# A change to a kernel

A Trainium2 kernel in Tile. Each change is traced through the code before it is run; then its result is given, and at the end why.

## The inputs

From the reference program:

~~~python
D_MODEL = 1024
BATCH = 1
SEQ = 128
DEPTH = 2
DEC_BATCH = 1
DEC_SEQ = 512
PAST_LEN = 128
GRID_W = 64
N_EVEN = (DEPTH + 1) // 2
N_ODD = DEPTH // 2
MIX_A = D_MODEL // 2
A_GROUP = 16
A_GROUPS = MIX_A // A_GROUP
S5_N = 64
MIX_B = D_MODEL - MIX_A
NA_HEADS = 8
NA_HD = MIX_B // NA_HEADS
NA_KH = 8
NA_KW = 16
QBLK = 128
DN_HEADS = 8
DN_DK = D_MODEL // DN_HEADS
DN_DV = D_MODEL // DN_HEADS
DN_CONV = 5
DN_CHUNK = 64
D_FF = 4 * D_MODEL
EPS = 1e-6
kernel_name = "hybrid_s5_natten_gdn_diffusion_step"
~~~

The reference program's inputs, by name, type and shape:

~~~text
x_prompt: float32 [1, 128, 1024]
x_sample: float32 [1, 512, 1024]
c: float32 [1, 1024]
cache_na_k: float32 [1, 1, 128, 8, 64]
cache_na_v: float32 [1, 1, 128, 8, 64]
state_s5_re: float32 [1, 1, 2, 32, 64]
state_s5_im: float32 [1, 1, 2, 32, 64]
state_dn: float32 [1, 1, 2, 8, 128, 128]
c_ctx: float32 [1024]
norm_mix_g: float32 [2, 1024]
norm_ff_g: float32 [2, 1024]
w_mod: float32 [2, 1024, 6144]
b_mod: float32 [2, 6144]
w_ff1: float32 [2, 1024, 4096]
w_ff2: float32 [2, 4096, 1024]
w_in_e: float32 [1, 1024, 2048]
w_out_e: float32 [1, 1024, 1024]
s5_lam_re: float32 [1, 2, 32, 64]
s5_lam_im: float32 [1, 2, 32, 64]
s5_log_dt: float32 [1, 2, 32]
s5_b_re: float32 [1, 2, 32, 64, 16]
s5_b_im: float32 [1, 2, 32, 64, 16]
s5_c_re: float32 [1, 2, 32, 16, 64]
s5_c_im: float32 [1, 2, 32, 16, 64]
s5_d: float32 [1, 512]
s5_w_glu: float32 [1, 512, 512]
s5_b_glu: float32 [1, 512]
na_rpb: float32 [1, 8, 15, 31]
w_in_o: float32 [1, 1024, 4128]
dn_conv_w: float32 [1, 5, 3072]
dn_a_log: float32 [1, 2, 8]
dn_dt_bias: float32 [1, 2, 8]
dn_norm_g: float32 [1, 128]
w_out_o: float32 [1, 1024, 1024]
final_norm_g: float32 [1024]
~~~

## The kernel

This version passes the check below. Parts that the changes do not touch are left out, as marked.

~~~python
import contextlib
import math
import numpy as np
import concourse.bacc as bacc
import concourse.bass as bass
import concourse.tile as tile
from concourse import mybir
from concourse.bass_utils import run_bass_kernel_spmd
F32 = mybir.dt.float32
F32R = mybir.dt.float32r
I32 = mybir.dt.int32
AF = mybir.ActivationFunctionType
# ... lines 13 to 16 left out
T = 640
HB = 320
EPS = 1e-6
NEG = -1e30
MAGIC = 12582912.0
HALVES = (slice(0, 320), slice(320, 640))
PARTS = (((slice(0, 128), 0), (slice(128, 320), 1)), ((slice(320, 640), 1),))
def _blk(w):
    k, n = w.shape
    return np.ascontiguousarray(w.reshape(k // 128, 128, n // 128, 128).transpose(2, 1, 0, 3))
def _blk256(w):
    k, n = w.shape
# ... lines 29 to 32 left out
def layout(i):
# ... lines 34 to 61 left out
    cw = np.concatenate(cols)
    ab = np.zeros((1024, 128), f)
    for n, s in enumerate((4096, 4104, 4112, 4120)):
        ab[:, 32 * n:32 * n + 8] = wo[:, s:s + 8]
    o["wino"] = np.concatenate([_blk(ab), _blk(wo[:, cw]), _blk(wo[:, 3072:4096])], 0)
    o["wouto"] = _blk(i["w_out_o"][0])
    o["convw"] = np.ascontiguousarray(i["dn_conv_w"][0][:, cw].reshape(5, 24, 128).transpose(2, 1, 0))
# ... lines 69 to 92 left out
    dd = np.zeros((4, 32, 4, 2), f)
    dd[:, :16] = d.transpose(2, 3, 0, 1)
    o["s5d"] = np.ascontiguousarray(dd.reshape(128, 8))
# ... lines 96 to 99 left out
    bias = np.full((8, 3, 128, 256), NEG, f)
    for kind, (c0, k0) in enumerate(((0, 0), (16, 8), (48, 32))):
# ... lines 102 to 107 left out
        bias[:, kind][:, ok] = rpb[:, dr[ok], dc[ok]]
    o["nab"] = np.ascontiguousarray(bias.reshape(4, 2, 3, 128, 256).transpose(0, 3, 2, 1, 4))
    o["ckT"] = np.ascontiguousarray(i["cache_na_k"][0, 0].reshape(128, 4, 128).transpose(2, 1, 0))
    o["cv"] = np.ascontiguousarray(i["cache_na_v"][0, 0].reshape(128, 512))
    cst = np.zeros((128, 128 + 128 + 128 + 16 + 4 + 128), f)
    cst[:, :128] = np.eye(128)
    jj, ii = np.meshgrid(np.arange(128), np.arange(128), indexing="ij")
    cst[:, 128:256] = np.where(jj <= ii, 0, NEG)
    cst[:, 256:384] = np.where(jj >= ii, 0, NEG)
    cst[:, 384:400] = np.tile(np.concatenate([np.eye(16), np.zeros((16, 16))]), (4, 1))
    cst[:64, 400] = -1.0
    cst[64:, 400] = 1.0
    cst[:, 402:404] = 1.0
    cst[:, 404:532] = np.kron(np.eye(4), np.tril(np.ones((32, 32))))
    o["cst"] = cst
# ... lines 123 to 125 left out
class Build:
    def __init__(self, tc, A, O, dbg=None):
        self.tc, self.nc, self.A, self.O, self.dbg = tc, tc.nc, A, O, dbg
    def ap(self, t, offset, ap):
        return bass.AP(tensor=t.tensor, offset=t.offset + offset, ap=[list(x) for x in ap])
    def ps(self, tag):
        return self.psum.tile([128, 512], F32, name=tag, tag=tag, bufs=2)
    def tl(self, shape, tag, dt=F32, bufs=None):
        P = self.PA if tag in ("ct", "rt", "L", "s5tmp") else self.P
        return P.tile(shape, dt, name=tag, tag=tag, bufs=bufs or self.BUFS.get(tag, 1))
# ... lines 136 to 152 left out
    def weight(self, src, kt=8, j=0):
        nc = self.nc
        raw = self.wp.tile([128, 8, 128], F32, name="raw", tag="raw", bufs=2)
        P, th, tl, bufs = (self.wp, "whi", "wlo", 2) if j < 2 else (self.WX, *(self.WT or (f"whix{j}", f"wlox{j}", 1)))
        hi = P.tile([128, 8, 128], F32R, name="whi", tag=th, bufs=bufs)
        lo = P.tile([128, 8, 128], F32R, name="wlo", tag=tl, bufs=bufs)
        nc.sync.dma_start(out=raw[:, :kt], in_=src)
# ... lines 160 to 163 left out
    def mm_step(self, w, rhs, h, k, kt, p, n, c0=0):
# ... lines 165 to 167 left out
        s = slice(c0 + h * n, c0 + h * n + n)
# ... lines 169 to 171 left out
    def gemm(self, srcs, rhs, evac, kt=8, lead=1, tail=1, mid=None, after=None, n=HB, tags=("pg",)):
        M = len(srcs)
# ... lines 174 to 178 left out
        for i, (m, g) in enumerate(groups):
            ws = [self.weight(s, kt, j) for j, s in enumerate(srcs[m:m + g])]
            for h in range(2):
                done = 0
                if i == 0 and h == 0:
                    done = lead
                    ps = [bank() for _ in ws[:lead]]
                    for k in range(kt):
                        for w, p in zip(ws, ps):
                            self.mm_step(w, rhs, h, k, kt, p, n)
                    for j, p in enumerate(ps):
# ... lines 190 to 192 left out
                for j, w in list(enumerate(ws))[done:]:
# ... lines 194 to 202 left out
    def mod_setup(self):
# ... lines 204 to 206 left out
        th = self.cp.tile([128, 8, 2], F32, name="cth")
        nc.scalar.activation(th, ct, AF.Tanh, scale=0.5)
        nc.vector.scalar_tensor_tensor(th, th, 1.0, ct, op0=ALU.add, op1=ALU.mult)
        self.sc = self.cp.tile([128, 8, 32], F32, name="scond")
        nc.vector.memset(self.sc, 0.0)
        nc.vector.tensor_scalar(self.sc[:, :, 0:2], th, 0.5, None, op0=ALU.mult)
# ... lines 213 to 219 left out
    def mod_load(self, l, nb, kh, P, tag=None):
# ... lines 221 to 227 left out
    def mod_half(self, l, nb, kh, P, tag="pc", row=None, dst=None):
# ... lines 229 to 238 left out
        if kh == 1:
# ... lines 240 to 250 left out
            nc.vector.tensor_tensor(self.mod[l][:, 2 * nb:2 * nb + 2] if dst is None else dst, tmp,
                                    self.bm[:, l, 2 * nb:2 * nb + 2].unsqueeze(2).to_broadcast([128, 2, 2]),
                                    op=ALU.add)
    def mod_list(self, l, c0, c1):
        return [(l, nb, kh) for nb in range(c0 * 4, c1 * 4) for kh in range(2)]
    def mod_scale(self, l, chunk, ni, name):
        nc = self.nc
        a = self.cp.tile([128, 8, 2], F32, name=name)
        nc.vector.scalar_tensor_tensor(a, self.mod[l][:, chunk * 8:chunk * 8 + 8], 1.0,
                                       self.ng[:, ni].unsqueeze(2).to_broadcast([128, 8, 2]),
# ... lines 261 to 274 left out
    def rstd_bcast(self, st, tag="pc"):
        nc = self.nc
        ps = self.ps(tag)
        tiles = (0, 128, 192)
        for i, t0 in enumerate(tiles):
# ... lines 280 to 284 left out
        for i in (2, 1, 0):
            nc.tensor.transpose(bc[:, tiles[i]:tiles[i] + 128], y[:, i:i + 1].to_broadcast([128, 128]), self.ident)
        return bc
    def norm_step(self, h, k, x, bc, a, sh, dst, first=False):
# ... lines 289 to 291 left out
        for s, cond in PARTS[h]:
            ls = slice(s.start - h * HB, s.stop - h * HB)
            nc.vector.scalar_tensor_tensor(f[:, ls], x[:, s], a[:, cond:cond + 1], bc[:, ls], op0=ALU.mult, op1=ALU.mult)
            b = sh[:, cond:cond + 1]
            nc.scalar.activation(hi[:, s], f[:, ls], AF.Identity, bias=b)
            if (k % 2 == 0):
                nc.vector.scalar_tensor_tensor(lo[:, s], f[:, ls], b, hi[:, s], op0=ALU.add, op1=ALU.subtract)
            else:
                nc.scalar.activation(f[:, ls], f[:, ls], AF.Identity, bias=b)
# ... lines 301 to 308 left out
    def start(self, x, dst, P):
# ... lines 310 to 329 left out
        for i, pair in enumerate(pairs):
# ... lines 331 to 335 left out
            nc.vector.scalar_tensor_tensor(md[1], md[1], 1.0, self.ng[:, 0, 2 * i:2 * i + 2].unsqueeze(2).to_broadcast([128, 2, 2]),
                                           op0=ALU.add, op1=ALU.mult)
            for k in (2 * i, 2 * i + 1):
                for h in range(2):
                    self.norm_step(h, k, x[k], bcs[h], md[1][:, k % 2], md[0][:, k % 2], dst[k], True)
                for j, w in enumerate(ws):
# ... lines 342 to 356 left out
    def residual(self, x, l, chunk, m, h, p, st):
        nc = self.nc
        for s, cond in PARTS[h]:
            ls = slice(s.start - h * HB, s.stop - h * HB)
# ... lines 361 to 364 left out
    def quarters(self, hn, pool, tpool):
        nc = self.nc
        V = nc.vector
        AD, SU = ALU.add, ALU.subtract
        Ts = [[tpool.tile([128, 4, HB], F32R, name=f"T{i}{n}") for n in "hl"] for i in range(1, 4)]
        a, b = HALVES
        def split(f, hi, lo):
# ... lines 372 to 381 left out
        for k in range(4):
# ... lines 383 to 391 left out
            split(f, Ts[0][0][:, k], Ts[0][1][:, k])
            f, g = diff(q(B2, b), q(B1, b), True)
            split(f, Ts[2][0][:, k], Ts[2][1][:, k])
            V.tensor_tensor(g, f, B1[0][:, a], op=AD)
            V.tensor_tensor(g, g, B1[1][:, a], op=AD)
            split(g, Ts[1][0][:, k], Ts[1][1][:, k])
            yield Ts
        for k in range(4):
            f = diff((Ts[1][0][:, k], Ts[1][1][:, k]), (hn[4 + k][0][:, a], hn[4 + k][1][:, a]))
            split(f, hn[k][0][:, b], hn[k][1][:, b])
        yield Ts
    def seven(self, srcs, hn, Ts, evac, pool, after):
        nc = self.nc
        V = nc.vector
        AD, SU = ALU.add, ALU.subtract
# ... lines 407 to 421 left out
        def prep(i, j):
# ... lines 423 to 433 left out
            src = (A11, S2, A12, A21, S1, A22, S2)[j]
# ... lines 435 to 437 left out
            nc.scalar.activation(t[:, 0:4], src, AF.Copy)
            (V if j % 2 else nc.gpsimd).tensor_tensor(t[:, 4:8], src, t[:, 0:4], op=SU)
# ... lines 440 to 449 left out
        for o, (i, j) in enumerate(order):
# ... lines 451 to 484 left out
    def mlp(self, l, x, hn, st_next, pool, fillers, norm=None, between=(), last=None, tpool=None):
# ... lines 486 to 493 left out
        for q in range(4):
            def split(m, h, sq):
# ... lines 496 to 498 left out
            def ev1(m, h, p):
# ... lines 500 to 502 left out
                split(m, h, p)
            def ev7(m, h, r, p):
                nc.scalar.activation(r, r, AF.Relu)
                nc.scalar.activation(p, r, AF.Square)
                split(m, h, p)
# ... lines 508 to 533 left out
        for m, t in zip(between[2:], [f"T{i}{n}" for i in range(1, 4) for n in "hl"]):
# ... lines 535 to 541 left out
    def s5_params(self, P, sm, ring):
        nc, A = self.nc, self.A
        V = nc.vector
# ... lines 545 to 563 left out
        M, AD, SU = ALU.mult, ALU.add, ALU.subtract
# ... lines 565 to 581 left out
        for n, pl in enumerate((ring, ring, P, P)):
# ... lines 583 to 585 left out
        sgn = self.cst[:, 400:401]
# ... lines 587 to 624 left out
        bx = lambda a: a.unsqueeze(2).to_broadcast([128, 64, 16])
# ... lines 626 to 633 left out
        V.tensor_tensor(Bb2, bc[1], bx(qr), op=M)
        V.tensor_tensor(tmp, bc[0], bx(qis), op=M)
        V.tensor_tensor(Bb2, Bb2, tmp, op=SU)
        V.tensor_scalar(Bb2, Bb2, sgn, None, op0=M)
        nc.gpsimd.tensor_scalar(bc[2], bc[2], sgn, -1.0, op0=M, op1=M)
        self.Bb1, self.Bb2, self.C1, self.C2 = Bb1, Bb2, bc[2], bc[3]
        pr, pi = (P.tile([128, T], F32, name=n)[:, :576].rearrange("p (a b) -> p a b", b=9) for n in ("pwr", "pwi"))
        wk = ring.tile([128, 4, 32, 4], F32, name="pw", tag="mraw", bufs=16)
        w1, w2 = wk[:, 0], wk[:, 1]
        for d in range(2):
            ps = slice(32 * d, 32 * d + 32)
            def rg(a, b):
                return slice(a, b + 1) if d == 0 else slice(8 - b, 8 - a + 1)
# ... lines 647 to 650 left out
            V.tensor_copy(w(pr, 1, 1), lbr[:, ps].unsqueeze(2))
            V.tensor_copy(w(pi, 1, 1), lbi[:, ps].unsqueeze(2))
            for n in (1, 2, 4):
                xr, xi = w(pr, 1, n), w(pi, 1, n)
                yr = w(pr, n, n).to_broadcast([128, 32, n])
                yi = w(pi, n, n).to_broadcast([128, 32, n])
# ... lines 657 to 663 left out
        self.pr, self.pi = pr, pi
# ... lines 665 to 677 left out
        for d in range(2):
            for n, a in enumerate((c8, s8)):
                nc.gpsimd.tensor_copy(e[64 * d:64 * d + 64, n, :, 1:2], a[64 * d:64 * d + 64, 32 * d:32 * d + 32].unsqueeze(2))
        self.turns(e[:, 0], e[:, 1], 1, 8, wk[:, 2], wk[:, 3], nc.gpsimd)
    def s5_unit(self, b, d, P, U, tb):
        nc = self.nc
        V = nc.vector
        G = nc.gpsimd
        M, AD, SU = ALU.mult, ALU.add, ALU.subtract
        p0 = d * 32 + b * 8
        ps = slice(p0, p0 + 8)
        bc4 = lambda a, ax, sh: a.unsqueeze(ax).to_broadcast(sh)
        sh = [128, 8, 8, 16]
        ks = slice(0, 8) if d == 0 else slice(1, 9)
# ... lines 692 to 709 left out
        V.tensor_tensor(ct, ct, t2, op=SU)
# ... lines 711 to 722 left out
        V.tensor_copy(W[:, :, ex:ex + 1], self.s5x0[:, ps].unsqueeze(2))
# ... lines 724 to 729 left out
        sgn = self.cst[:, 400:401]
        def swap(src, name):
            o = self.tl([128, 8, 82], "s5g")
            nc.sync.dma_start(out=o[0:64], in_=src[64:128])
            nc.sync.dma_start(out=o[64:128], in_=src[0:64])
            return o
        def rotate(src, op, out):
            sw = swap(src, "sw")
            m = self.tl([128, 8, 82], "s5g")
            for so, c_, s_, w_, m_ in zip(segs(src), tab(tb[:, 0]), tab(tb[:, 1]), segs(sw), segs(m)):
# ... lines 740 to 745 left out
        nc.scalar.activation(d0, self.s5rho[:, ps].unsqueeze(2).to_broadcast([128, 8, 82]), AF.Copy)
# ... lines 747 to 758 left out
        V.tensor_copy(self.s5fin[:, p0:p0 + 8].unsqueeze(2), Sv[:, :, fin:fin + 1])
        return ct, S
    def turns(self, c, s, n0, n1, w1, w2, eng):
        M, AD, SU = ALU.mult, ALU.add, ALU.subtract
        n = n0
        while n < n1:
            xr, xi = c[:, :, 1:n + 1], s[:, :, 1:n + 1]
            yr = c[:, :, n:n + 1].to_broadcast(list(xr.shape))
            yi = s[:, :, n:n + 1].to_broadcast(list(xr.shape))
# ... lines 768 to 799 left out
    def s5_taps(self, b, P, ct):
        nc = self.nc
        V = nc.vector
        kk = P.tile([128, 2, 15, 16], F32, name="kk")
        pk = []
        for d in range(2):
            p = self.ps("pb")
            pk.append(p[:, :256].rearrange("p (r k q) -> p r k q", r=2, q=16))
            ks = slice(0, 8) if d == 0 else slice(1, 9)
# ... lines 809 to 817 left out
        for r in range(2):
            V.scalar_tensor_tensor(kk[:, r, 7], self.cst[:, 384:400], self.s5d[:, 2 * b + r:2 * b + r + 1],
# ... lines 820 to 830 left out
    def s5_back(self, b, P, U, ct, S, L):
        nc = self.nc
        V = nc.vector
# ... lines 834 to 858 left out
        V.tensor_scalar(q2, q2, 0.044715, 1.0, op0=ALU.mult, op1=ALU.add)
        V.tensor_tensor(q2, q2, y, op=ALU.mult)
        nc.scalar.activation(q2, q2, AF.Tanh, scale=math.sqrt(2.0 / math.pi))
        z = self.tl([128, 656], "s5o")
        V.scalar_tensor_tensor(z, q2, 1.0, y, op0=ALU.add, op1=ALU.mult)
# ... lines 864 to 866 left out
    def attention(self, hp, qkv, ab, P):
        nc = self.nc
        V = nc.vector
# ... lines 870 to 875 left out
        for hh in range(2):
# ... lines 877 to 882 left out
        def block(qs, keys, vts, kind):
# ... lines 884 to 888 left out
            pc = self.ps("pc") if kind is not None else None
            out = [pl, pc]
            for hh in range(2):
                for p, (kt, k0, w) in zip(out, keys):
# ... lines 893 to 896 left out
            else:
                V.tensor_tensor(S[:, :, :256], two(pl, 256), biases[kind], op=ALU.add)
                nc.scalar.activation(S[:, :, 256:n], two(pc, 128), AF.Copy)
            V.tensor_reduce(ss[:, :, 0:1], S[:, :, :n], axis=AX.X, op=ALU.max)
            V.tensor_scalar(ss[:, :, 1:2], ss[:, :, 0:1], -1.0, None, op0=ALU.mult)
            for hh in range(2):
                nc.scalar.activation(S[:, hh, :n], S[:, hh, :n], AF.Exp, bias=ss[:, hh, 1:2],
# ... lines 904 to 917 left out
            po = self.ps("pc")
            for hh in range(2):
                for i, v in enumerate(vts):
# ... lines 921 to 931 left out
        yield block(slice(0, 128), [(kT, 0, 128)], [vt[:, 0]], None)
        cv = self.cvt[:, hp * 128:hp * 128 + 128]
        for b, (k0, va, vb, kind) in enumerate(((0, 1, 2, 0), (64, 5, 6, 1), (192, 6, 7, 1), (256, 3, 4, 2))):
            yield block(slice(128 + 128 * b, 256 + 128 * b), [(kT, 128 + k0, 256), (self.ckT[:, hp], 0, 128)],
                  [vt[:, va], vt[:, vb], cv], kind)
    def proj_u(self):
# ... lines 938 to 940 left out
        def ev_u(m, h, p):
# ... lines 942 to 946 left out
            c0, c1, lo = (0, 24, 128) if h == 0 else (24, 64, 0)
            nc.scalar.activation(us[m][:, :, c0:c1].rearrange("p j c -> p c j"),
# ... lines 949 to 954 left out
    def even_s5(self, hn, P, fillers):
        nc, A, tc = self.nc, self.A, self.tc
        V = nc.vector
# ... lines 958 to 963 left out
        nc.sync.dma_start(out=self.cvt, in_=A["cv"])
        qkv = [[None] * 3 for _ in range(4)]
        tmp = {}
        def ev(n, h, p):
# ... lines 968 to 974 left out
            for o, i in jobs:
                nc.scalar.activation(o, i, AF.Copy, scale=0.125 if m == 1 else 1.0)
            if h == 1 and m == 0:
                p = self.ps("pc")
# ... lines 979 to 982 left out
            if h == 1 and m == 2:
                offs = [0, 128, 256, 384, 512, 192, 320, 448]
                vt = self.tl([128, 8, 128], "vts")
                for r in range(2):
                    p = self.ps("pc")
# ... lines 988 to 1006 left out
        held = None
        Us = [self.s5_load(t) for t in ust[:2]]
        for b in range(5):
# ... lines 1010 to 1015 left out
            if held:
                with tc.high_priority(offset=-1000):
                    zs.append(self.s5_back(b - 1, P, *held))
            held = (*cur, self.s5_pull(kd)) if cur else None
# ... lines 1020 to 1028 left out
    def even_gate(self, zds, P):
        nc, A = self.nc, self.A
        V = nc.vector
        bglu = self.cp.tile([128, 4], F32, name="bglu")
        nc.sync.dma_start(out=bglu, in_=A["bglu"])
        V.tensor_scalar(bglu, bglu, 0.5, None, op0=ALU.mult)
# ... lines 1035 to 1048 left out
        def ev_g(m, h, p):
# ... lines 1050 to 1053 left out
            nc.scalar.activation(sg, p, AF.Tanh, scale=0.25, bias=bglu[:, m:m + 1])
            V.scalar_tensor_tensor(sg, sg, 1.0, zm[m][:, h * 328:h * 328 + 328], op0=ALU.add, op1=ALU.mult)
            sv = sg.rearrange("p (j c) -> p j c", c=82)
            for o, n, c0 in ((0, 16, 65), (128, 64, 0)):
                hi, lo = (t[:, o:o + 8 * n].rearrange("p (c j) -> p j c", j=8)[:, 4 * h:4 * h + 4] for t in ab[m])
                nc.scalar.activation(hi, sv[:, :, c0:c0 + n], AF.Copy, scale=0.25)
# ... lines 1060 to 1062 left out
    def gates(self, P):
        nc, A = self.nc, self.A
        V = nc.vector
        M, AD, SU = ALU.mult, ALU.add, ALU.subtract
# ... lines 1067 to 1073 left out
        def ev(m, h, p):
            s = HALVES[h]
            nc.scalar.activation(x[:64, s], p[:64], AF.Identity, bias=gpar[:64, 0:1])
            nc.scalar.activation(GB[64:128, s], p[64:128], AF.Tanh, scale=0.5)
# ... lines 1078 to 1084 left out
        nc.scalar.activation(e[:64], e[:64], AF.Exp, scale=-1.0)
        nc.scalar.activation(e[:64], e[:64], AF.Ln, bias=1.0)
# ... lines 1087 to 1093 left out
        V.memset(G2, 0.0)
        for d in range(2):
            r = slice(32 * d, 32 * d + 8)
            g = GB[r].rearrange("p (c t) -> p c t", t=128)
            l = 127 if d == 0 else 0
            V.tensor_tensor(G2[r].rearrange("p (c t) -> p c t", t=128), g[:, :, l:l + 1].to_broadcast([8, 5, 128]), g, op=SU)
        self.gbd = self.dp.tile([32, T], F32, name="gbd")
        for n in range(4):
            nc.sync.dma_start(out=self.ap(self.gbd, 2 * n * T, [[8 * T, 4], [T, 2], [1, T]]), in_=GB[32 * n:32 * n + 8])
        self.dump("gb", GB)
        self.col = self.P.tile([128, 5, 4, 8], F32, name="gcol")
        self.kds = self.P.tile([128, 5, 2, 8], F32, name="gkd")
        self.ngc = self.P.tile([128, 5, 2, 8], F32, name="ngc")
        self.neg = self.P.tile([128, 5, 2, 8], F32, name="gneg")
        for src, dst, n in ((GB, self.col, 4), (G2, self.kds, 2)):
            for c0, c1 in ((0, 4), (4, 5)):
                p = self.ps("pc")
                for c in range(c0, c1):
                    nc.tensor.transpose(p[:, 128 * (c - c0):128 * (c - c0) + 128], src[:, 128 * c:128 * c + 128], self.ident)
                v = p.rearrange("p (c k h) -> p c k h", c=4, h=32)[:, :c1 - c0, :n, :8]
                V.tensor_copy(dst[:, c0:c1], v)
        V.tensor_scalar(self.ngc, self.col[:, :, 0:2], -1.0, None, op0=M)
        nc.scalar.activation(self.neg, self.col[:, :, 0:2], AF.Exp)
        V.tensor_scalar(self.neg, self.neg, -1.0, None, op0=M)
        nc.scalar.activation(self.kds, self.kds, AF.Exp)
        yield
    def gdn_project(self, pr, hn, P, first=None, mid=None):
        nc, A = self.nc, self.A
        V = nc.vector
        M, AD, SU = ALU.mult, ALU.add, ALU.subtract
        out = {}
        cb = {}
        rq = self.sp.tile([128, 5, 2], F32, name="rq", tag="rq", bufs=2)
        pd = dict(pd=self.dp.tile([128, 5, 8, 128], F32, name=f"pd{pr}"))
        def keep(kind, hh, src):
            nc.sync.dma_start(out=pd["pd"][:, :, 2 * kind + hh], in_=src)
        ktok = [self.tl([128, 5, 128], "ktok") for hh in range(2)]
        vtok = [self.tl([128, 5, 128], "vtok") for hh in range(2)]
        def squares(ty):
            p = self.ps("pc")
            for hh in range(2):
                for c0, c1 in ((0, 3), (3, 5)):
                    sq = P.tile([128, 4, 128], F32, name="tsq", bufs=1)
                    nc.scalar.activation(sq[:, :c1 - c0].rearrange("p a b -> p (a b)"),
                                         out[2 * ty + hh][:, 128 * c0:128 * c1], AF.Square)
                    for c in range(c0, c1):
                        i = 2 * c + hh
                        nc.tensor.matmul(p[:, 2 * i:2 * i + 2], sq[:, c - c0], self.ones2, start=True, stop=True)
            ssq = self.sp.tile([128, 10], F32, name="ssq", tag="ssq", bufs=2)
            V.tensor_scalar(ssq, p[:, 0:20:2], EPS, None, op0=AD)
            return self.rsqrt(self.sp, ssq, 10, "l2n").rearrange("p (c h) -> p c h", h=2)
        def normalize(rk):
            for hh in range(2):
                nc.vector.tensor_tensor(ktok[hh], ktok[hh], rk[:, :, hh:hh + 1].to_broadcast([128, 5, 128]), op=M)
                keep(2, hh, ktok[hh])
            khT = [self.tl([128, 5, 128], "khT") for hh in range(2)]
            for part in range(3):
                p = self.ps("pc")
                jobs = [(c, part) for c in range(1, 5)] if part < 2 else [(0, 0), (0, 1)]
                for i, (c, hh) in enumerate(jobs):
                    nc.tensor.transpose(p[:, 128 * i:128 * i + 128], ktok[hh][:, c], self.ident)
                if part < 2:
                    nc.scalar.activation(khT[part][:, 1:5].rearrange("p a b -> p (a b)"), p, AF.Copy)
                else:
                    for hh in range(2):
                        V.tensor_copy(khT[hh][:, 0], p[:, 128 * hh:128 * hh + 128])
            for hh in range(2):
                keep(0, hh, khT[hh])
            pd["kT"] = khT
        def tok(ty):
            for part in range(3):
                p = self.ps("pc")
                jobs = [(c, part) for c in range(1, 5)] if part < 2 else [(0, 0), (0, 1)]
                for i, (c, hh) in enumerate(jobs):
                    nc.tensor.transpose(p[:, 128 * i:128 * i + 128], out[2 * ty + hh][:, 128 * c:128 * c + 128], self.ident)
                n = len(jobs)
                pv = p.rearrange("p (a b) -> p a b", a=4)[:, :n]
                dst = ktok if ty == 0 else vtok
                if part < 2:
                    nc.scalar.activation(dst[part][:, 1:5], pv, AF.Copy)
                else:
                    for hh in range(2):
                        V.tensor_copy(dst[hh][:, 0], pv[:, hh])
        def ev(m, h, p):
            if h == 0:
                cb[m] = self.tl([128, 646], "cb")
                for a in (0, 130, 644):
                    nc.gpsimd.memset(cb[m][:, a:a + 2], 0.0)
                nc.scalar.activation(cb[m][:, 2:130], p[:, :128], AF.Copy)
                nc.scalar.activation(cb[m][:, 132:324], p[:, 128:320], AF.Copy)
                return
# ... lines 1185 to 1207 stand in the diff
                tok(0)
                normalize(rk)
            if m == 3:
                V.tensor_scalar(rq, squares(1), 128.0 ** -0.5, None, op0=M)
            if m == 5:
                tok(2)
            if mid:
                mid(m, pd)
            if m in (2, 3):
                keep(1, m - 2, cv[:, 0:T].rearrange("p (c t) -> p c t", c=5))
            if m == 5:
                for hh in range(2):
                    keep(3, hh, vtok[hh])
        w = [A["wino"][1 + 6 * pr + m] for m in range(6)]
        if first:
            first, ev0 = first
            def evac(m, h, p):
                if m:
                    ev(m - 1, h, p)
                else:
                    ev0(m, h, p)
                    if h:
                        next(first)
            self.WX, self.WT = P, ("gTT", "gTT", 2)
            self.gemm([A["wino"][0]] + w, hn, evac, lead=2, tags=("pg", "pa"))
            self.WT = None
        else:
            self.gemm(w, hn, ev, lead=1)
        pd["rq"] = rq
        return pd
    def decay(self, bc, c, pr):
        nc = self.nc
        m = self.cst[:, 128:384].rearrange("p (d b) -> p d b", d=2).unsqueeze(2).to_broadcast([128, 2, 2, 128])
        v = bc.rearrange("p (d h) b -> p d h b", d=2)
        nc.gpsimd.tensor_tensor(v, v, m, op=ALU.add)
        for u in range(4):
            d, hh = divmod(u, 2)
            nc.scalar.activation(bc[:, u], bc[:, u], AF.Exp, bias=self.ngc[:, c, d, 2 * pr + hh:2 * pr + hh + 1])
    US = 4 * (32 * 128 + 32)
    def gdn_group(self, pr, c, pd, P, ub, ud, ed):
        nc = self.nc
        V = nc.vector
        E = P.tile([128, 4, 128], F32, name="gbg", bufs=2)
        nc.sync.dma_start(out=E, in_=self.ap(self.gbd, 8 * pr * T + c * 128, [[0, 128], [T, 4], [1, 128]]))
        bt = P.tile([128, 4, 128], F32, name="gbb", bufs=1)
        nc.sync.dma_start(out=bt, in_=self.ap(self.gbd, (8 * pr + 4) * T + c * 128, [[0, 128], [T, 4], [1, 128]]))
        self.decay(E, c, pr)
        nc.sync.dma_start(out=ed[:, c], in_=E)
        pk = self.ps("pb")
        for hh in range(2):
            nc.tensor.matmul(pk[:, hh * 128:hh * 128 + 128], pd["kT"][hh][:, c], pd["kT"][hh][:, c],
                             start=True, stop=True)
        pv = pk[:, :256].rearrange("p (h b) -> p h b", h=2)
        uf = P.tile([128, 4, 128], F32, name="gau", bufs=2)
        v4 = lambda t: t.rearrange("p (d h) b -> p d h b", d=2)
        V.tensor_tensor(v4(uf), pv.unsqueeze(1).to_broadcast([128, 2, 2, 128]), v4(E), op=ALU.mult)
        nc.gpsimd.tensor_tensor(uf, uf, bt, op=ALU.mult)
        o = c * 2 * self.US
        for d in range(2):
            nc.sync.dma_start(out=self.ap(ud, o + 10 * d * self.US, [[128, 128], [self.US, 2], [1, 128]]),
                              in_=uf[:, 2 * d:2 * d + 2])
        ut = P.tile([128, 2, 128], F32, name="gut", bufs=1)
        V.transpose(ut.rearrange("p a b -> p (a b)"), uf[:, 2:4].rearrange("p a b -> p (a b)"))
        utd = self.dp.tile([2 * self.US], F32, name=f"utd_{pr}_{c}", tag="utd", bufs=10)
        nc.sync.dma_start(out=self.ap(utd, 0, [[128, 128], [self.US, 2], [1, 128]]), in_=ut)
        for d, src, o in ((0, ud, o), (1, utd, 0)):
            nc.sync.dma_start(out=ub[16 * c + 8 * d:16 * c + 8 * d + 8],
                              in_=self.ap(src, o, [[self.US // 4, 8], [128, 32], [1, 32]]))
    def gdn_blocks(self, pr, ub, P):
        nc = self.nc
        V = nc.vector
        D = ub
        V.memset(D.rearrange("p a b -> p (a b)")[:, 0:1024:33], 1.0)
        tmp = P.tile([80, 256], F32, name="sbt", bufs=1)
        for j in range(31):
            n, m = 31 - j, j + 1
            t = tmp[:, :n * m].rearrange("p (a b) -> p a b", b=m)
            V.tensor_tensor(t, ub[:, j, j + 1:32].unsqueeze(2).to_broadcast([80, n, m]),
                            D[:, j, 0:m].unsqueeze(1).to_broadcast([80, n, m]), op=ALU.mult)
            V.tensor_tensor(D[:, j + 1:32, 0:m], D[:, j + 1:32, 0:m], t, op=ALU.subtract)
            if j < 30:
                tmp = P.tile([80, 256], F32, name="sbt", bufs=1)
        dd = self.dp.tile([20, 4, 1024], F32, name="dd", tag="dd", bufs=2)
        nc.sync.dma_start(out=dd.rearrange("a b c -> (a b) c"), in_=D.rearrange("p a b -> p (a b)"))
        return dd
# ... lines 1293 to 1313 stand in the diff
        def bank(n):
            return self.ps("pb")[:, :320].rearrange("p (c h j) -> p c h j", c=5, h=2)
        p = bank(0)
        for c, hh in CH:
            for a in (0, 64):
                x, y = slice(a, a + 32), slice(a + 32, a + 64)
                mm(p[y, c, hh], uo[:, 0, c, hh, a:a + 32], D[:, c, hh, x], a + 32)
                mm(p[x, c, hh], uo[:, 1, c, hh, a:a + 32], D[:, c, 2 + hh, y], a)
        X = cm[:, :10].rearrange("p (c h) j -> p c h j", c=5)
        ACT.activation(X, p, AF.Copy)
        pD, pT = bank(0), bank(0)
        for c, hh in CH:
            mm(pD[32:64, c, hh], TT[:, c, hh, 32:64], X[:, c, hh], 32)
            mm(pD[64:96, c, hh], TT[:, c, 2 + hh, 64:96], X[:, c, hh], 64)
        ACT.activation(D[32:64, :, 0:2, 0:32], pD[32:64], AF.Copy, scale=-1.0)
        ACT.activation(D[64:96, :, 2:4, 96:128], pD[64:96], AF.Copy, scale=-1.0)
        for c, hh in CH:
            for a in (0, 64):
                x, y = slice(a, a + 32), slice(a + 32, a + 64)
                mm(pT[x, c, hh], X[:, c, hh], TT[:, c, hh, y], a)
                mm(pT[y, c, hh], X[:, c, hh], TT[:, c, 2 + hh, x], a + 32)
        for a in (0, 64):
            x, y = slice(a, a + 32), slice(a + 32, a + 64)
            ACT.activation(TT[x, :, 0:2, y], pT[x], AF.Copy, scale=-1.0)
            ACT.activation(TT[y, :, 2:4, x], pT[y], AF.Copy, scale=-1.0)
        x, y = slice(0, 64), slice(64, 128)
        Y = cm.rearrange("p (c h a) j -> p c h (a j)", c=5, h=2)
        parts = ((0, 4), (4, 5))
        for c0, c1 in parts:
            p = self.ps("pb").rearrange("p (c h j) -> p c h j", c=4, h=2)
            for c in range(c0, c1):
                for hh in range(2):
                    mm(p[y, c - c0, hh], uo[:, 0, c, hh, 32:96], D[:, c, hh, x], 64)
                    mm(p[x, c - c0, hh], uo[:, 1, c, hh, 0:64], D[:, c, 2 + hh, y], 0)
            ACT.activation(Y[:, c0:c1], p[:, :c1 - c0], AF.Copy)
        for c0, c1 in parts:
            p = self.ps("pb").rearrange("p (c h j) -> p c h j", c=4, h=2)
            for c in range(c0, c1):
                for hh in range(2):
                    mm(p[x, c - c0, hh], Y[:, c, hh], TT[:, c, hh, y], 0)
                    mm(p[y, c - c0, hh], Y[:, c, hh], TT[:, c, 2 + hh, x], 64)
            ACT.activation(TT[x, c0:c1, 0:2, y], p[x, :c1 - c0], AF.Copy, scale=-1.0)
            ACT.activation(TT[y, c0:c1, 2:4, x], p[y, :c1 - c0], AF.Copy, scale=-1.0)
        for c in range(5):
            bt = self.col[:, c, 2:4, 2 * pr:2 * pr + 2]
            if c % 2:
                for u in range(4):
                    ACT.activation(TT[:, c, u], TT[:, c, u], AF.Identity, scale=bt[:, u // 2, u % 2:u % 2 + 1])
            else:
                v = TT[:, c].rearrange("p (d h) b -> p d h b", d=2)
                V.tensor_tensor(v, v, bt.unsqueeze(3).to_broadcast([128, 2, 2, 128]), op=ALU.mult)
        return TT
    CHAIN = dict(otok=("otok", 2), cka=("cka", 3), ckb=("ckb", 3), cbc=("cbc", 2), cgq=("cgq", 2), ckd=("ckd", 2),
                 cR=("cR", 1), cS=("cS", 2))
    LATE = dict(otok=("ktok", 2), cka=("cv", 3), ckb=("khT", 2), cbc=("gbg", 2), cgq=("vtok", 2), ckd=("gau", 2),
                cR=("tsq", 1), cS=("cb", 2))
    def gdn_chain(self, pr, pd, TT, P, roles, bank):
        nc = self.nc
        V = nc.vector
        M, AD, SU = ALU.mult, ALU.add, ALU.subtract
        def ct(shape, role):
            tag, bufs = roles[role]
            return P.tile(shape, F32, name=role, tag=tag, bufs=bufs)
        otok = [ct([128, 5, 128], "otok") for hh in range(2)]
        def psum():
            return self.ps(bank)
        held = {}
        def load(c):
            if c not in held:
# ... lines 1383 to 1389 stand in the diff
            if t == 4:
                held.clear()
            lds = [load(c) for c in cu]
            bc = ct([128, 4, 128], "cbc")
            for d in range(2):
                nc.sync.dma_start(out=bc[:, 2 * d:2 * d + 2], in_=pd["ed"][:, cu[2 * d], 2 * d:2 * d + 2])
            gq = gl = None
            if t:
                gq = ct([128, 4, 128], "cgq")
                for d in range(2):
                    nc.sync.dma_start(out=gq[:, 2 * d:2 * d + 2],
                                      in_=self.ap(self.gbd, (8 * pr + 2 * d) * T + cu[2 * d] * 128,
                                                  [[0, 128], [T, 2], [1, 128]]))
                nc.scalar.activation(gq, gq, AF.Exp)
# ... lines 1404 to 1411 stand in the diff
                                 start=True, stop=True)
            V.tensor_tensor(bc, p.rearrange("p (a b) -> p a b", a=4), bc, op=M)
            return cu, lds, bc, gq, gl, kdec(cu, lds) if t < 4 else None
        def kdec(cu, lds):
            k = ct([128, 4, 128], "ckd")
            for u in range(4):
                d, hh = divmod(u, 2)
                nc.scalar.activation(k[:, u], lds[u][4 + hh], AF.Identity,
                                     scale=self.kds[:, cu[u], d, 2 * pr + hh:2 * pr + hh + 1])
            return k
        nxt = prep(0)
        cu, lds, ac, gq, gl, kd = nxt
        nxt = prep(1)
        p = psum()
        for u in range(4):
            nc.tensor.matmul(p[:, 128 * u:128 * u + 128], TT[:, cu[u], u], lds[u][6 + u % 2], start=True, stop=True)
        vn = ct([128, 4, 128], "cR")
        nc.scalar.activation(vn.rearrange("p a b -> p (a b)"), p, AF.Copy)
        po, pS = psum(), psum()
        for hh in range(2):
            for d in range(2):
                u = 2 * d + hh
                nc.tensor.matmul(po[:, 128 * hh:128 * hh + 128], vn[:, u], ac[:, u], start=(d == 0), stop=(d == 1))
        for u in range(4):
            nc.tensor.matmul(pS[:, 128 * u:128 * u + 128], kd[:, u], vn[:, u], start=True, stop=True)
        for hh in range(2):
            V.tensor_copy(otok[hh][:, 0], po[:, 128 * hh:128 * hh + 128])
        so = ct([128, 4, 128], "cS")
        nc.scalar.activation(so.rearrange("p a b -> p (a b)"), pS, AF.Copy)
        for d in range(2):
            nc.sync.dma_start(out=self.O["sd"][0, 0, d, 2 * pr:2 * pr + 2].rearrange("h k v -> k h v"),
                              in_=so[:, 2 * d:2 * d + 2])
        S = ct([128, 4, 128], "cS")
        nc.sync.dma_start(out=S, in_=self.A["sdn"][pr].rearrange("k d h v -> k (d h) v"))
        for t in range(1, 5):
            cu, lds, ac, gq, gl, kd = nxt
            if t < 4:
                nxt = prep(t + 1)
            prr = psum()
            for u in range(4):
                nc.tensor.matmul(prr[:, 128 * u:128 * u + 128], lds[u][u % 2], S[:, u],
                                 start=True, stop=True)
            R = ct([128, 4, 128], "cR")
            for u in range(4):
                d, hh = divmod(u, 2)
                V.scalar_tensor_tensor(R[:, u], prr[:, 128 * u:128 * u + 128],
                                       self.neg[:, cu[u], d, 2 * pr + hh:2 * pr + hh + 1],
                                       lds[u][6 + hh], op0=M, op1=AD)
            p = psum()
            for u in range(4):
                nc.tensor.matmul(p[:, 128 * u:128 * u + 128], TT[:, cu[u], u], R[:, u], start=True, stop=True)
            vn = R
            nc.scalar.activation(vn.rearrange("p a b -> p (a b)"), p, AF.Copy)
            po = psum()
            for u in range(4):
                o = po[:, 128 * u:128 * u + 128]
                nc.tensor.matmul(o, S[:, u], gq[:, u], start=True, stop=False)
                nc.tensor.matmul(o, vn[:, u], ac[:, u], start=False, stop=True)
            for u in range(4):
                src = po[:, 128 * u:128 * u + 128]
                dst = otok[u % 2][:, cu[u]]
                if t <= 2:
                    nc.scalar.activation(dst, src, AF.Copy)
                else:
                    V.tensor_tensor(dst, src, dst, op=AD)
            if t < 4:
                pS = psum()
                for u in range(4):
                    nc.tensor.matmul(pS[:, 128 * u:128 * u + 128], kd[:, u], vn[:, u], start=True, stop=True)
                Sn = ct([128, 4, 128], "cS")
                for u in range(4):
                    V.scalar_tensor_tensor(Sn[:, u], S[:, u], gl[:, u:u + 1], pS[:, 128 * u:128 * u + 128],
                                           op0=M, op1=AD)
                S = Sn
        od = self.dp.tile([2, 128, T], F32, name=f"od{pr}")
        p = psum()
        for hh in range(2):
            nc.sync.dma_start(out=od[hh], in_=otok[hh].rearrange("p c j -> p (c j)"))
            sq = self.tl([128, 5, 128], "osq")
            nc.scalar.activation(sq, otok[hh], AF.Square)
# ... lines 1492 to 1497 left out
        V.tensor_tensor(sm, sm, rq, op=M)
# ... lines 1499 to 1501 left out
        V.tensor_tensor(sc, r, rq, op=M)
# ... lines 1503 to 1523 left out
    def normed(self, hh, sc, ot, hi, lo):
        nc = self.nc
        V = nc.vector
        for c0, c1 in ((0, 3), (3, 5)):
            p = self.ps("pb" if hh else "pc")
            for c in range(c0, c1):
                i = 2 * c + hh
                nc.tensor.transpose(p[:, 128 * (c - c0):128 * (c - c0) + 128],
                                    sc[:, i:i + 1].to_broadcast([128, 128]), self.ident)
            s = slice(128 * c0, 128 * c1)
            V.tensor_tensor(ot[:, s], ot[:, s], p[:, :128 * (c1 - c0)], op=ALU.mult)
            nc.scalar.activation(hi[:, s], ot[:, s], AF.Copy)
            V.tensor_tensor(lo[:, s], ot[:, s], hi[:, s], op=ALU.subtract)
    def odd(self, hn, P, fillers, xd):
        nc, A, tc = self.nc, self.A, self.tc
        V = nc.vector
        first = self.gates(P)
        first = first, next(first)
        self.cw = self.P.tile([128, 24, 5], F32, name="cw")
        nc.sync.dma_start(out=self.cw, in_=A["convw"])
        V.tensor_scalar(self.cw, self.cw, 0.5, None, op0=ALU.mult)
        dngh = self.cp.tile([128, 1], F32, name="dngh")
        V.tensor_scalar(dngh, self.dng, 0.5, None, op0=ALU.mult)
        zds = [self.dp.tile([128, T], F32, name=f"zod{m}") for m in range(8)]
        def ev(m, h, p):
            s = HALVES[h]
            th = self.tl([128, HB], "cb")
            nc.scalar.activation(th, p, AF.Tanh, scale=0.5)
            V.scalar_tensor_tensor(th, th, 1.0, p, op0=ALU.add, op1=ALU.mult)
            nc.scalar.activation(th, th, AF.Copy, scale=dngh)
            nc.sync.dma_start(out=zds[m][:, s], in_=th)
# ... lines 1555 to 1568 left out
        def rest(pr, pd, gr, dd, late=False):
            TT = self.gdn_inverse(pr, gr, dd, P)
            ods.append(self.gdn_chain(pr, pd, TT, P, *((self.LATE, "pb") if late else (self.CHAIN, "pa"))))
# ... lines 1572 to 1580 left out
        held = None
        for pr in range(4):
# ... lines 1583 to 1591 left out
            if held:
                solve(*held)
            held = pr, pd, steps[0]
        with tc.high_priority(offset=2000):
            solve(*held)
# ... lines 1597 to 1606 left out
        for m in range(4):
            o = ot[:, m] if m < 3 else P.tile([128, T], F32, name="gcm")
# ... lines 1609 to 1620 left out
    def odd_out(self, oz, og, sc, x, st, P, go, mods):
        nc, A = self.nc, self.A
        V = nc.vector
        self.WX = P
        for hh in range(2):
# ... lines 1626 to 1629 left out
        for m, t in zip(mods, [f"w{n}x{i}" for i in range(2, 6) for n in ("hi", "lo")]):
# ... lines 1631 to 1633 left out
    def last(self, x, w2, hid, P):
        nc = self.nc
        V = nc.vector
# ... lines 1637 to 1639 left out
        ws = [self.weight(w, 8, j) for j, w in enumerate(w2)]
        for c0, n in ((0, 384), (384, 256)):
            nt = n // 128
            pt = [[self.ps(tag) for _ in range(2)] for tag in ("pa", "pb", "pc")[:nt]]
            sq = P.tile([128, 3, 8], F32, name="fsq", bufs=2)
            for m in range(8):
# ... lines 1646 to 1648 left out
                for s, cond in ((slice(0, 128), 0), (slice(128, 384), 1)) if c0 == 0 else ((slice(384, 640), 1),):
# ... lines 1650 to 1657 left out
            V.tensor_reduce(a[:, :nt].unsqueeze(2), sq[:, :nt], axis=AX.X, op=ALU.add)
            V.tensor_scalar(a[:, :nt], a[:, :nt], 1.0 / 1024, EPS, op0=ALU.mult, op1=ALU.add)
            r = self.rsqrt(P, a[:, :nt], nt, f"f{nt}")
            for t in range(nt):
                tt = c0 // 128 + t
                dst = self.O["ys"][0, 128 * tt - 128:128 * tt] if tt else self.O["yp"][0]
                for hf in range(2):
                    cs = slice(512 * hf, 512 * hf + 512)
                    o = P.tile([128, 512], F32, name="yo", bufs=4)
                    if t == nt - 1 and hf:
                        nc.scalar.activation(o, pt[t][hf], AF.Copy, scale=r[:, t:t + 1])
# ... lines 1669 to 1672 left out
    BUFS = dict(s5g=6, s5s=6, s5o=3, bp=1, bpt=1, ct=4, rt=2, vts=2,
                cv=3, khT=2, ktok=2, vtok=2, cb=2, otok=2, osq=1)
    def run(self, stop=None):
        nc, A, tc = self.nc, self.A, self.tc
        with contextlib.ExitStack() as es:
# ... lines 1678 to 1684 left out
            self.cst = self.cp.tile([128, 532], F32, name="cst")
            nc.sync.dma_start(out=self.cst, in_=A["cst"])
            self.ident = self.cst[:, 0:128]
            self.ones2 = self.cst[:, 402:404]
# ... lines 1689 to 1691 left out
            def split(name, pools):
                return [(P.tile([128, T], F32R, name=f"{name}h{k}", tag=f"hh{k}"),
                         P.tile([128, T], F32R, name=f"{name}l{k}", tag=f"hl{k}")) for k, P in enumerate(pools)]
            def norm(x, l, ch, ni, st, second=None):
                pools = [self.hA] * 2 + [second or self.hA] * 6
                dst = split(f"h{l}{ch}", pools)
# ... lines 1698 to 1700 left out
            def load(P, src, name):
                x = [P.tile([128, T], F32, name=f"{name}{k}") for k in range(8)]
                for k in range(8):
                    nc.sync.dma_start(out=x[k], in_=src(k))
# ... lines 1705 to 1707 left out
            with contextlib.ExitStack() as ph:
# ... lines 1709 to 1711 left out
                with phase("n0") as P:
                    x = load(P, lambda k: A["xT"][:, k], "x0")
                    hn = split("h00", [self.hA] * 8)
# ... lines 1715 to 1751 left out
                with phase("oe") as P:
# ... lines 1753 to 1768 left out
                    for m in mods:
                        self.mod_half(*m, P, tag="pc", row=(P, "mrow", 2))
# ... lines 1771 to 1799 left out
def kernel(**inputs):
    arrays = layout(inputs)
    nc = bacc.Bacc("TRN2", target_bir_lowering=False, num_devices=1)
    A = {k: nc.dram_tensor("in_" + k, v.shape, mybir.dt.from_np(v.dtype), kind="ExternalInput").ap()
# ... lines 1804 to 1809 left out
~~~

## The check

Each version is built for the chip and then run in the instruction-level simulator with its race detector on. The run must end, and the outputs must be finite and agree with the reference within bounds. A version can fail by a data race, a semaphore race, a deadlock, NaN or inf, wrong values, a read of memory that it has not written, or a refusal by the build. The simulator fills memory that was never written with NaN and refuses most reads of bytes that still belong to an earlier tile. Tile gives a tile its slot at its first write; tiles of one tag take their slots in the order in which the code first writes them, while other ready work may be reordered; a deadlock over slots is found when the kernel is built.

## Change 1, to the kernel above

~~~diff
--- before.py
+++ after.py
@@ -1185,23 +1185,18 @@
             nc.scalar.activation(cb[m][:, 324:644], p, AF.Copy)
             cw = self.cw[:, 6 * pr + m]
             cv = self.tl([128, 642], "cv")
-            nc.scalar.activation(cv, cb[m][:, 0:642], AF.Identity, scale=cw[:, 0:1])
-            split = m > 3 and pr > 0
-            for t in range(1, 4 if split else 5):
-                V.scalar_tensor_tensor(cv, cb[m][:, t:t + 642], cw[:, t:t + 1], cv, op0=M, op1=AD)
-            if split:
-                cy = cb[m][:, 4:646]
-                nc.scalar.activation(cy, cy, AF.Identity, scale=cw[:, 4:5])
-                nc.gpsimd.tensor_tensor(cv, cv, cy, op=AD)
-            th = cb[m][:, 0:642]
-            nc.scalar.activation(th, cv, AF.Tanh)
-            if m in (2, 3):
-                nc.scalar.activation(th, th, AF.Identity, bias=1.0)
-                nc.gpsimd.tensor_tensor(cv[:, 0:128], th[:, 0:128], cv[:, 0:128], op=M)
-                nc.gpsimd.tensor_tensor(cv[:, 128:T], th[:, 130:642], cv[:, 130:642], op=M)
-            else:
-                V.scalar_tensor_tensor(cv[:, 0:128], th[:, 0:128], 1.0, cv[:, 0:128], op0=AD, op1=M)
-                V.scalar_tensor_tensor(cv[:, 128:T], th[:, 130:642], 1.0, cv[:, 130:642], op0=AD, op1=M)
+            cl = self.ps("pc")
+            parts = ((cv[:, 0:128], 0), (cl, 130))
+            for o, c0 in parts:
+                nc.scalar.activation(o, cb[m][:, c0:c0 + o.shape[1]], AF.Identity, scale=cw[:, 0:1])
+            for t in range(1, 5):
+                for o, c0 in parts[::-1]:
+                    V.scalar_tensor_tensor(o, cb[m][:, c0 + t:c0 + t + o.shape[1]], cw[:, t:t + 1], o, op0=M, op1=AD)
+            th = cb[m]
+            for o, c0 in parts[::-1]:
+                nc.scalar.activation(th[:, c0:c0 + o.shape[1]], o, AF.Tanh)
+            for (o, c0), c1 in zip(parts[::-1], (128, 0)):
+                V.scalar_tensor_tensor(cv[:, c1:c1 + o.shape[1]], th[:, c0:c0 + o.shape[1]], 1.0, o, op0=AD, op1=M)
             out[m] = cv
             if m == 1:
                 rk = squares(0)
@@ -1293,21 +1288,24 @@
     def gdn_inverse(self, pr, ud, dd, P):
         nc = self.nc
         V, G, ACT = nc.vector, nc.gpsimd, nc.scalar
-        cm = P.tile([128, 20, 32], F32, name="gcm")
-        nc.sync.dma_start(out=cm, in_=self.ap(dd, 0, [[32, 128], [4096, 20], [1, 32]]))
         uo = P.tile([128, 2, 5, 2, 96], F32, name="guf")
         for d in range(2):
             nc.sync.dma_start(out=uo[:, d].rearrange("p c h j -> p (c h) j"), in_=self.ap(ud, 10 * d * self.US + 32 - 32 * d,
                                                         [[128, 128], [self.US, 10], [1, 96]]))
-        mask = self.cst[:, 404:532].rearrange("p (b j) -> p b j", b=4).unsqueeze(1).to_broadcast([128, 2, 4, 32])
         D = P.tile([128, 5, 4, 128], F32, name="gD")
         TT = P.tile([128, 5, 4, 128], F32, name="gTT", bufs=2)
+        for d, a in enumerate((D, TT)):
+            G.memset(a[:, :, 2 * d:2 * d + 2], 0.0)
+            for k in range(4):
+                r = slice(32 * k, 32 * k + 32)
+                for hh in range(2):
+                    nc.sync.dma_start(out=a[r, :, 2 * d + hh, r],
+                                      in_=self.ap(dd, 4096 * (2 * d + hh) + 1024 * k, [[32, 32], [16384, 5], [1, 32]]))
         two = lambda t, c, d: t[:, c, 2 * d:2 * d + 2].rearrange("p u j -> p (u j)")
         for c in range(5):
             for d, a, b in ((0, D, TT), (1, TT, D)):
-                src = cm[:, 4 * c + 2 * d:4 * c + 2 * d + 2].unsqueeze(2).to_broadcast([128, 2, 4, 32])
-                G.tensor_tensor(a[:, c, 2 * d:2 * d + 2].rearrange("p u (b j) -> p u b j", b=4), src, mask, op=ALU.mult)
                 V.transpose(two(b, c, d), two(a, c, d))
+        cm = P.tile([128, 20, 32], F32, name="gcm")
         CH = [(c, hh) for c in range(5) for hh in range(2)]
         def mm(out, l, r, col):
             nc.tensor.matmul(out, l, r, start=True, stop=True, tile_position=(0, col))
@@ -1383,7 +1381,7 @@
                 a = [ct([128, 4, 128], n) for n in ("cka", "ckb")]
                 for k in range(2):
                     nc.sync.dma_start(out=a[k], in_=pd["pd"][:, c, 4 * k:4 * k + 4])
-                held[c] = [a[k][:, i] for k in range(2) for i in range(4)]
+                held[c] = [a[k][:, i] for k in range(2) for i in range(4)] + [a[0][:, 2:4]]
             return held[c]
         def prep(t):
             cu = [t, t, 5 - t, 5 - t] if t else [0] * 4
@@ -1404,8 +1402,8 @@
                 gl = P.tile([128, 4], F32, name="cgl", bufs=4)
                 V.tensor_copy(gl[:, 0:2].unsqueeze(2), gq[:, 0:2, 127:128])
                 V.tensor_copy(gl[:, 2:4].unsqueeze(2), gq[:, 2:4, 0:1])
-                for u in range(4):
-                    nc.gpsimd.tensor_tensor(gq[:, u], gq[:, u], lds[u][2 + u % 2], op=M)
+                for d in range(2):
+                    V.tensor_tensor(gq[:, 2 * d:2 * d + 2], gq[:, 2 * d:2 * d + 2], lds[2 * d][8], op=M)
             p = psum()
             for u in range(4):
                 nc.tensor.matmul(p[:, 128 * u:128 * u + 128], lds[u][u % 2], lds[u][2 + u % 2],
~~~

### Trace

1. The diff, in order.
 - `ev`: tap 0, taps 1 to 4, tanh and the final multiply are rewritten. `cv` (tag "cv", 642 wide) holds columns 0:128. A new PSUM tile `cl = self.ps("pc")` ([128, 512], one bank) holds the other 512. `th` becomes all of `cb[m]`, and the GpSimd branches go.
 - `gdn_inverse`: the load of `cm` from `dd` goes, and so does the `mask` multiply. `D` and `TT` halves are memset to 0, then 16 DMAs put 32x32 blocks from `dd` on the block diagonal. `cm` is allocated later.
 - `load`: `held[c]` gains a ninth entry, `a[0][:, 2:4]`.
 - `prep`: four GpSimd multiplies become two Vector multiplies with `lds[2 * d][8]`.

2. Convolution ranges. `cb[m]` has zeros at 0:2, 130:132 and 644:646, and data at 2:130 and 132:644. For `(cv[:, 0:128], 0)`, t=0 reads 0:128, t=2 reads 2:130 and t=4 reads 4:132. For `(cl, 130)`, t=0 reads 130:642, t=2 reads 132:644 and t=4 reads 134:646, ending at the tile's last column. The old code computed columns 128:130 of the convolution as well and never used them. The arithmetic is the same five taps. In-bounds holds at every t.

3. Are the PSUM operands legal? ScalarE writes `cl` in fp32, a 4-byte dtype. Each tap reads `cb[m]` from SBUF and `o` from PSUM, so one tensor input lies in PSUM, as the Trainium skill's PSUM page permits. The final multiply takes `th` from SBUF and `cl` from PSUM, again one. No GpSimd instruction names `cl`. A 512-column fp32 tile is 2048 bytes, exactly one bank.

4. Does `th = cb[m]` destroy input still needed? The tanh writes 130:642 and 0:128 after all taps of the same segment. The other segment's taps also precede both tanh lines in program order, and tile access tracking orders the overwrites (for instance 130:132, read by segment 0 at t=4, before the write of 130:642). The zip pairs `(cl, 130)` with c1=128 and `(cv[:, 0:128], 0)` with c1=0, so `cv` receives 128:640 and 0:128. Columns 640:642 stay unwritten; `tok`, `squares` and `keep` stop at 640. That closes unwritten reads here.

5. Can the additional "pc" tile block a slot? `cl` is last read in the same `ev`, before `squares(0)` or `tok` takes a "pc" tile. Its inputs are `cb[m]` and `cw`, neither dependent on a later "pc" tile. So no cycle follows from the printed lines.

6. Addressing of the new `dd` loads. Old: `cm[p, u, j]` = offset 32p + 4096u + j, with p = 32k + r and u = 4c + 2d + hh. New: `4096 * (2 * d + hh) + 1024 * k` with strides 32 for r, 16384 for c, 1 for j. For c=0, d=0, hh=0, k=0 both give 32r + j. For c=2, d=1, hh=0, k=2 both give 32768 + 8192 + 2048 + 32r + j. For c=4, d=1, hh=1, k=3 the base is 65536 + 12288 + 3072 = 80896, and the last element is 80896 + 992 + 31 = 81919, the end of 20*4096 = 81920. The destination `a[r, :, 2 * d + hh, r]` has 32 partitions stepped by dim 0, then 5 and 32, matching the source. Placement is right and in bounds.

7. Is every byte of `D` and `TT` written before being read? `G.memset(a[:, :, 2 * d:2 * d + 2], 0.0)` covers `D` slots 0:2 and `TT` slots 2:4, and the DMAs overwrite diagonal blocks. `V.transpose` then fills `TT` 0:2 and `D` 2:4. Memset, DMA and transpose overlap in tracked tiles, so they are ordered. `cm` is first written by `ACT.activation(X, p, AF.Copy)` over `cm[:, :10]`, and `Y` is written for c 0:4 and 4:5, all 640 columns, before its reads. No stale read.

8. What did the mask do besides picking the diagonal block? The constant is `np.kron(np.eye(4), np.tril(np.ones((32, 32))))`. The kron with eye picks the block; the tril also zeroes j > r inside each block. The new code supplies the first part through memset and placement. Is the second part already true of `dd`?

9. Contents of `dd`. In `gdn_blocks`, `D = ub`, so the solve is in place. The memset `[:, 0:1024:33]` writes only the diagonal. Trip j=0 writes `D[:, 1:32, 0:1]`; trip j=15 writes `D[:, 16:32, 0:16]`; trip j=30 writes `D[:, 31:32, 0:31]`. All have row > column. The factor `ub[:, j, j + 1:32]` is read from the strict upper triangle, which no line writes. The whole 1024-element block is then sent to `dd`. Hence `dd` keeps the original coefficients above the diagonal.

10. Are those coefficients zero? For d=0, `uf` is k·k times `E` times `bt`, where the `decay` mask is `np.where(jj <= ii, 0, NEG)` with j on the partition. The retained part is column >= row: the strict upper triangle is nonzero and the lower one is zeroed by the exponential. For d=1 the retained part is jj >= ii, and `V.transpose` of 32x32 blocks into `ut` turns the diagonal blocks upper as well before `utd` feeds `ub`. Both directions carry nonzero values there. The solve itself needs them, since otherwise its result would be the identity.

11. Where they go. `D` slots 0:2 now have U above the diagonal of each 32x32 block where the inverse has zeros, and the transposes copy this to `TT` slots 0:2; the d=1 halves get it likewise. The coupling matmuls, such as `mm(p[y, c, hh], uo[:, 0, c, hh, a:a + 32], D[:, c, hh, x], a + 32)`, take these columns. The later copies into `TT` write only off-diagonal blocks, so the spurious entries in diagonal blocks survive the beta scaling. To first order the true off-diagonal inverse is minus those coefficients transposed, so the spurious entries are of the same order. They reach `TT[:, cu[u], u]` in every chunk, hence `vn`, the state written to `sd` and the outputs. All are finite.

12. Chain hunks. `a[0]` holds pd slots 0:4: khT for two heads, then q for two heads. Entry 8 is slots 2:4, q for hh 0 and 1, equal to the old `lds[u][2 + u % 2]`. `lds[0][8]` and `lds[2][8]` pick chunks t and 5-t. Both operands are [128, 2, 128] in SBUF, starting at partition 0. `gl` copies its columns before the in-place product. Same result.

13. Weighing. The convolution, the addressing and the chain edit close. Losing the tril half of the mask is certain on every schedule and in every chunk, while nothing found stops the build, races or yields NaN. The forecast is a run that ends with finite but wrong recurrence states and outputs; the check's exact bound is not printed, yet the error is comparable with the terms being computed.

Verdict before the run: it gives wrong values (chance of passing: 4 in 100).

### Result

The version produced NaN or inf.

~~~text
NonfiniteError: dt.float32@otok_11635_set:[[640, 128], [1, 640]]_acted has 4609 nonfinite elements, 5.626220703125%
~~~

## Trying a fix

Steps 8 to 11 found the fault; only "finite" was wrong. The unmasked coefficients likely amplify through `TT` and the state until values overflow when `otok` is squared: 4609 of 128 × 640 elements (5.626%). A repair must zero `ub` above the diagonal; `gdn_blocks` does so without restoring the mask.

~~~diff
--- before.py
+++ after.py
@@ -1280,4 +1280,5 @@
             V.tensor_tensor(t, ub[:, j, j + 1:32].unsqueeze(2).to_broadcast([80, n, m]),
                             D[:, j, 0:m].unsqueeze(1).to_broadcast([80, n, m]), op=ALU.mult)
+            V.memset(D[:, j, j + 1:32], 0.0)
             V.tensor_tensor(D[:, j + 1:32, 0:m], D[:, j + 1:32, 0:m], t, op=ALU.subtract)
             if j < 30:
~~~

Trip j alone reads `ub[:, j, j + 1:32]`, so clearing that run after its product loses no input. The 31 trips cover the strict upper triangle, and `dd` then holds what the old mask left, for both directions. The memsets write an existing tile, so no slot or space is added, and Tile orders them before the DMA. A different fault hidden behind the overflow, in the convolution or the block loads, remains the main risk, but it looks small. Chance of passing: 90 in 100.

The patched version passed the check.

The pass confirms that clearing the entries above the diagonal in `ub` is enough; the patched version was not run on a chip. It shows neither how large the values grew nor that any other hunk is right taken alone. The patch cures the fault and keeps the placed copies, at the price of 31 memsets on Vector in `gdn_blocks`. A multiply by `self.cst[:, 404:532]` in `gdn_inverse`, after the DMAs and before `V.transpose`, would also serve, so a repair need not zero `ub` itself, as the try said it must.

## Why change 1 failed

The rule is that a buffer solved in place holds the inverse only where the solve writes it. Elsewhere it still holds the solve's input. Before the change, the `np.tril` factor of the constant in `layout` protected the reader, because `G.tensor_tensor` multiplied every block by it before `V.transpose`. A chip would compute the same wrong factor, so it would be harmed too; that follows from the code.

The trace in hindsight. Steps 8 to 10 reached the real cause, and the patched version bears it out. The error is in step 11, "All are finite", carried into step 13's "nothing found stops the build, races or yields NaN". Finite entries in `TT` were taken to mean finite results after a recurrence.

Step 11 called the spurious entries "of the same order" as the true ones and did not ask how they grow on the way to the outputs. The printed code multiplies them at two coupling levels and applies them in each chunk. For t = 1 to 3 the state `S` is fed back through `lds[u][u % 2]`, `TT` and `kd`, and `otok` is squared at the end. That gave reason to rank overflow beside wrong values. The code alone does not fix which comes first, because the sizes depend on input values that are not printed.

To carry over. When a masked multiply is replaced by placed copies, check every factor of the mask against what the source buffer holds, above all after an in-place solve. If the lost factor feeds a recurrence, test for overflow before forecasting finite wrong values.
